# A change to a kernel

A Trainium2 kernel in raw Bass for eight cores. Each change is traced through the code before it is run; then its result is given, and at the end why.

## The inputs

From the reference program:

~~~python
D_MODEL = 1024
BATCH = 1
SEQ = 512
DEPTH = 1
N_META = 16
EPS = 1e-6
NEG_INF = -1e30
FOX_HEADS = 8
FOX_HEAD_DIM = 64
FOX_BLOCK = 128
FOX_W = FOX_HEADS * FOX_HEAD_DIM
GDN_HEADS = 8
GDN_HEAD_DIM = 128
GDN_CHUNK = 64
GDN_CONV = 4
GDN_W = GDN_HEADS * GDN_HEAD_DIM
N_BRANCH = 2
D_FF = 2816
FFN_CONV = 3
IN_SIZES = [FOX_W, FOX_W, FOX_W, FOX_HEADS,
            GDN_W, GDN_W, GDN_W, GDN_HEADS, GDN_HEADS,
            GDN_W,
            N_BRANCH * D_MODEL]
D_IN = int(sum(IN_SIZES))
IN_SPLIT = [int(c) for c in np.cumsum(IN_SIZES)[:-1]]
kernel_name = "hybrid_fox_gdn_convffn_trunk"
_drawn_inputs = setup_inputs
def setup_inputs(seed: int = 0) -> dict:
    key = jax.random.key(seed)
    ks = jax.random.split(key, 20)
    f32 = jnp.float32
    def nrm(k, shape, scale):
        return jax.random.normal(k, shape, f32) * scale
    dt = jnp.exp(jax.random.uniform(ks[7], (DEPTH, GDN_HEADS), f32, np.log(1e-3), np.log(1e-1)))
    return {
        "x": nrm(ks[0], (BATCH, SEQ, D_MODEL), 1.0),
        "meta_tokens": nrm(ks[1], (N_META, D_MODEL), 1.0),
        "norm1_g": 1.0 + nrm(ks[2], (DEPTH, D_MODEL), 0.02),
        "w_in": nrm(ks[3], (DEPTH, D_MODEL, D_IN), D_MODEL ** -0.5),
        "fox_f_bias": 2.0 + nrm(ks[4], (DEPTH, FOX_HEADS), 0.5),
        "fox_q_norm_g": 1.0 + nrm(ks[5], (DEPTH, FOX_HEAD_DIM), 0.02),
        "fox_k_norm_g": 1.0 + nrm(ks[6], (DEPTH, FOX_HEAD_DIM), 0.02),
        "gdn_conv_w": nrm(ks[8], (DEPTH, GDN_CONV, 3 * GDN_W), GDN_CONV ** -0.5),
        "gdn_a_log": jnp.log(jax.random.uniform(ks[9], (DEPTH, GDN_HEADS), f32, 1.0, 16.0)),
        "gdn_dt_bias": jnp.log(jnp.expm1(dt)),
        "gdn_norm_g": 1.0 + nrm(ks[10], (DEPTH, GDN_HEAD_DIM), 0.02),
        "w_branch_a": nrm(ks[11], (DEPTH, FOX_W, D_MODEL), FOX_W ** -0.5),
        "w_branch_b": nrm(ks[12], (DEPTH, GDN_W, D_MODEL), GDN_W ** -0.5),
        "w_out": nrm(ks[13], (DEPTH, D_MODEL, D_MODEL), D_MODEL ** -0.5),
        "norm2_g": 1.0 + nrm(ks[14], (DEPTH, D_MODEL), 0.02),
        "w_up": nrm(ks[15], (DEPTH, D_MODEL, 2 * D_FF), D_MODEL ** -0.5),
        "ffn_conv_w": nrm(ks[16], (DEPTH, FFN_CONV, 2 * D_FF), FFN_CONV ** -0.5),
        "w_down": nrm(ks[17], (DEPTH, D_FF, D_MODEL), D_FF ** -0.5),
    }
def setup_inputs(seed=0):
    import zlib
    import numpy as np
    out = dict(_drawn_inputs(seed))
    spreads = {}
    factors = {'norm1_g': 4.06,
     'fox_q_norm_g': 8.0,
     'fox_k_norm_g': 8.0,
     'gdn_norm_g': 7.487,
     'norm2_g': 12.74}
    for name, (base, spread) in spreads.items():
        noise = np.random.default_rng([zlib.crc32(name.encode()), seed]).standard_normal(out[name].shape)
        drawn = base * np.exp(spread * noise) if base else spread * noise
        out[name] = __import__('jax').numpy.asarray(drawn.astype(out[name].dtype))
    for name, factor in factors.items():
        out[name] = (out[name] * factor).astype(out[name].dtype)
    return out
~~~

## The kernel

This version passes the check below. Parts that the changes do not touch are left out, as marked.

~~~python
from contextlib import ExitStack
import numpy as np
import concourse.bass as bass
import concourse.mybir as mybir
F32 = mybir.dt.float32
F32R = mybir.dt.float32r
ACT = mybir.ActivationFunctionType
ALU = mybir.AluOpType
AX = mybir.AxisListType
P = 128
CORES = 8
D = 1024
SEQ = 512
N_META = 16
L = SEQ + N_META
HL = L // 2
T = 88
NT = L // T
KD = D // P
EPS = 1e-6
FOX_HEADS, FOX_DIM = 8, 64
FOX_BLOCKS = FOX_HEADS * FOX_DIM // P
# ... lines 23 to 29 left out
O0 = L - OWN
Q_IN = OWN + GDN_TAPS
QI0 = L - Q_IN
# ... lines 33 to 41 left out
R_GRP = 32
# ... lines 43 to 141 left out
SIDE_STEPS = [s for s in STEPS if s[0] in ("first", "k_root", "tok", "q_norm", "fq_norm", "k_norm", "fk_root", "fk_norm", "head_g", "head_b",
                                           "mats", "turn_v", "aqk")]
SIDE_NO = {s: n for n, s in enumerate(SIDE_STEPS)}
UNITS = [("kv" if s[0] == "split" else "own", s[1]) for s in STEPS if s[0] in ("split", "own")] + POST
V_UNITS, M_UNITS = (n // UNIT for n in (NT * FOX_HEADS * FOX_DIM, 2 * NT * ITEM))
V_PLACE, M_PLACE = RING, RING + 1
LATE_UNITS, LATE_PLACES = 4, (RING + 2, RING + 3)
def unit_loads():
    loads = [(n % RING, [u]) for n, u in enumerate(UNITS[:-len(POST)])]
    sizes = [1] * RING + [V_UNITS, M_UNITS] + [LATE_UNITS] * len(LATE_PLACES)
    left, place = list(POST), 0
    while left:
        loads.append((place, left[:sizes[place]]))
        left = left[sizes[place]:]
        place = (place + 1) % len(sizes)
    return loads
LOADS = unit_loads()
PLACE = {u: (place, i) for place, units in LOADS for i, u in enumerate(units)}
LAST_THERE = [([[]] + [units for p, units in LOADS[:n] if p == place])[-1] for n, (place, _) in enumerate(LOADS)]
NTH_LOAD = {u: sum(p == place for p, _ in LOADS[:n + 1]) for n, (place, units) in enumerate(LOADS) for u in units}
MLP = [u for u in POST if u[0] in ("up", "down")]
UP_UNITS = sum(u[0] == "up" for u in MLP)
GROUP = 4 * P
GROUP_UNITS = KD * GROUP // UNIT
GROUPS = 2 * D_FF // GROUP
GROUP_BLOCKS = GROUP // P // 2
MLP_SLOTS = 6
ON_POOL = [m for m in range(len(MLP)) if m % 2]
ON_VECTOR = [m for m in range(len(MLP)) if m not in ON_POOL]
USED_NO = {u: n + 1 for n, u in enumerate([u for u in UNITS if u[0] != "kv" and u not in MLP])}
def side_by_side(widths):
    at, out = 0, {}
    for name, w in widths:
# ... lines 175 to 181 stand in the diff
                              ("fq_gain", 1), ("fk_gain", 1),
                              ("gdn_taps", GDN_TAPS * 2 * HEADS), ("q_taps", GDN_TAPS * HEADS),
                              ("ffn_taps", FFN_TAPS * 2 * FF_BLOCKS)])
def build_trunk(nc, x_t, w_small, w_units, params, consts, selects, mask, tri, tri_solved, out_t):
    ctx = ExitStack()
    with ctx:
        def sb(scope, name, shape, dt=F32):
            return scope.enter_context(nc.sbuf_tensor(name, shape, dt))
        sems = {}
        def sem(name):
            if name not in sems:
                sems[name] = ctx.enter_context(nc.semaphore(name))
            return sems[name]
        cst = sb(ctx, "cst", [P, C_COLS])
        prm = sb(ctx, "prm", [P, P_COLS])
        ones = sb(ctx, "ones", [P, P])
        ring = sb(ctx, "ring", [P, RING, UNIT])
        h_own = sb(ctx, "h_own", [P, KD, Q_IN])
        gate = [sb(ctx, f"gate{s}", [P, KD, OWN]) for s in range(2)]
        z = sb(ctx, "z", [P, HEADS, OWN])
        own_sq_flat = sb(ctx, "own_sq", [P, HEADS * OWN + OWN_PAD])
        own_root = sb(ctx, "own_root", [P, HEADS, OWN])
        o_raw = sb(ctx, "o_raw", [P, HEADS, OWN])
        fox_o_flat = sb(ctx, "fox_o", [P, FOX_BLOCKS * OWN + OWN_PAD])
        v_mem = sb(ctx, "v_mem", [P, NT * FOX_HEADS * FOX_DIM])
        m_mem = sb(ctx, "m_mem", [P, 2 * NT * ITEM])
        with ExitStack() as mixing:
            tok = sb(mixing, "tok", [T, NT, S_END])
            a_coef = sb(mixing, "a_coef", [R_END, 2])
            g_end = sb(mixing, "g_end", [P, HEADS, NT])
            fq = sb(mixing, "fq", [P, FOX_BLOCKS, OWN])
            q_in = sb(mixing, "q_in", [P, HEADS, Q_IN])
            q = sb(mixing, "q", [P, HEADS, OWN])
            q_g = sb(mixing, "q_g", [P, HEADS, OWN])
# ... lines 216 to 224 stand in the diff
                x_in = sb(early, "x_in", [P, KD, L])
                sq = sb(early, "sq", [P, 2, L])
                root1 = sb(early, "root1", [P, L])
                h32 = sb(early, "h32", [P, 2, L])
                small_raw = sb(early, "small_raw", [P, KD, R_END])
                small_hi = sb(early, "small_hi", [P, KD, R_END], F32R)
                small_lo = sb(early, "small_lo", [P, KD, R_END], F32R)
                sel_raw = sb(early, "sel_raw", [P, SELECTS, P])
            k_c = sb(mixing, "k_c", [P, HEADS, L])
            v_c = sb(mixing, "v_c", [P, HEADS, L])
            fk = sb(mixing, "fk", [P, FOX_BLOCKS, L])
            with ExitStack() as window:
                h_hi = sb(window, "h_hi", [P, KD, L], F32R)
                h_lo = sb(window, "h_lo", [P, KD, L], F32R)
                w_hi = sb(window, "w_hi", [P, 2, UNIT], F32R)
                w_lo = sb(window, "w_lo", [P, 2, UNIT], F32R)
                conv_in = sb(window, "conv_in", [P, 2, GDN_TAPS - 1 + L])
                work = sb(window, "work", [P, 2, L])
                decay = sb(window, "decay", [T, NT, T])
                conv_out = sb(window, "conv_out", [P, 2, L])
                tanh_out = sb(window, "tanh_out", [P, L])
            inv_t_wide = sb(mixing, "inv_t", [TP, 2, NT, ITEM])
            a_t = sb(mixing, "a_t", [T, HEADS, OWN])
            x_own = sb(mixing, "x_own", [P, KD, OWN])
            x_t_blocks = sb(mixing, "x_t_blocks", [TP, 2, SYSTEMS, TB])
            inv = sb(mixing, "inv", [2 * TB, 2, SYSTEMS, 2 * TB])
            with ExitStack() as attention:
                fq_head = sb(attention, "fq_head", [P, FOX_HEADS, OWN])
                ident_r = sb(attention, "ident_r", [TP, OWN], F32R)
                mask_r = sb(attention, "mask_r", [TP, L], F32R)
                prob = sb(attention, "prob", [OWN, 3, L])
                prob_t = sb(attention, "prob_t", [TP, 2, NT * OWN + OWN_PAD])
                neg_max = sb(attention, "neg_max", [OWN, FOX_HEADS])
                p_sum = sb(attention, "p_sum", [OWN, FOX_HEADS])
                p_rec = sb(attention, "p_rec", [OWN, FOX_HEADS])
            state = sb(mixing, "state", [P, 2, HEADS, DH])
            v_b = sb(mixing, "v_b", [TP, 2, HH, DH])
            k_d = sb(mixing, "k_d", [TP, 2, HH, DH])
            resid = sb(mixing, "resid", [TP, 2, HH, DH])
            u_new = sb(mixing, "u_new", [TP, 2, HH, DH])
# ... lines 265 to 279 left out
        ff_u_lo = sb(ctx, "ff_u_lo", [P, FF_BLOCKS, OUT_TOKENS], F32R)
        mlp_lo = sb(ctx, "mlp_lo", [P, MLP_SLOTS, UNIT], F32R)
        ps = ctx.enter_context(nc.psum_tensor("ps", [P, 8, 512], F32))
        v_tok = v_mem[0:TP, :].rearrange("p (t c) -> p t c", t=NT)
        st = [m_mem[0:R_END, i * L:(i + 1) * L] for i in range(4)]
        stat = m_mem[0:S_END, 4 * L:5 * L]
        f_sum, nf_sum = (m_mem[0:R_GRP, i * L:(i + 1) * L] for i in (5, 6))
        m_t = m_mem[0:T, :].rearrange("p (h c j t) -> p h c j t", h=2, c=NT, j=HH)
        UNIT_PLACES = [ring[:, i, :] for i in range(RING)] + [v_mem[:, :], m_mem[:, :]]
        UNIT_PLACES += [late[:, i, :] for i in range(len(LATE_PLACES))]
        def blocks_of(buf, n, w=OWN):
            return buf[:, 0:n * w].rearrange("p (j t) -> p j t", t=w)
        own_sq, fox_o = blocks_of(own_sq_flat, HEADS), blocks_of(fox_o_flat, FOX_BLOCKS)
        fq_root = own_sq[:, FOX_BLOCKS:2 * FOX_BLOCKS, :]
        ob, mixed = (blocks_of(b, KD) for b in (ob_flat, mixed_flat))
        def const(name, rows=P, cols=P):
            return cst[0:rows, CONST[name]:CONST[name] + cols]
        def param(name, i=0, rows=P):
            return prm[0:rows, PARAM[name] + i:PARAM[name] + i + 1]
        def pair(a, rows=P):
            return ps[0:rows, 2 * a:2 * a + 2, 0:HL]
        SIDE = 3
        def halves(ap):
            return ap.rearrange("p (h n) -> p h n", h=2)
        def tiles_of(ap, w):
            return ap.rearrange("p h (t c) -> p h t c", c=w)
        def chunks(ap):
            return ap.rearrange("p (h t) c -> p h t c", h=2)
        def own_pair(a, rows=P):
            return ps[0:rows, 2 * a:2 * a + 2, 0:BANK_BLOCKS * OWN]
        def own_halves(ap):
            return ap.rearrange("p (h j) t -> p h (j t)", h=2)
        def flat(ap):
# ... lines 313 to 319 stand in the diff
            return UNIT_PLACES[place][:, at:at + P]
        def wait_loaded(engine, unit):
            engine.wait_ge(sem(f"w_loaded{PLACE[unit][0]}"), 16 * NTH_LOAD[unit])
        SIDE_READY, SIDE_FREE = sem("side_ready"), sem("side_free")
        TAKEN = [sem("taken0"), sem("taken1")]
        UNIT_USED = sem("unit_used")
        def blocks_of_group(g):
            return range(g * GROUP_BLOCKS, (g + 1) * GROUP_BLOCKS) if 0 <= g < GROUPS else ()
        def wait_low(engine, m):
            if m in ON_POOL:
                engine.wait_ge(sem("w_lo"), len(KV) + ON_POOL.index(m) + 1)
            else:
                engine.wait_ge(sem("w_lo_mlp"), ON_VECTOR.index(m) + 1)
        def input_low(engine, ops, k):
            engine.wait_ge(sem("n1_hi"), k + 1)
            ops.tensor_tensor(h_lo[:, k, :], h32[:, k % 2, :], h_hi[:, k, :].bitcast(F32), ALU.subtract
                              ).then_inc(sem(f"n1_lo{k % 2}"), 1)
        def taps_over_tokens(i):
            at = PARAM["q_taps"] + i * HEADS
            return prm[:, at:at + HEADS].unsqueeze(2).broadcast_to([P, HEADS, OWN])
        mask_raw = x_own[0:OWN, :, :].rearrange("p k t -> p (k t)")
        lanes = [b[0:LANES, :, :].rearrange("p a t -> p (a t)")[:, 0:TB * TB].rearrange("p (s t) -> p s t", t=TB)
                 for b in (conv_out, work)]
        merge_mx = state[0:TP, :, :, :].rearrange("p s h d -> p (s h d)")[:, 0:2 * MERGE * 2 * TB].rearrange(
            "p (s w) -> p s w", s=2)
        def outer(half, j, rows, cols):
            at = j % 2 * (TB * TB // 4)
            buf = decay.rearrange("p n t -> p (n t)") if half else tanh_out
            return buf[0:LANES, at:at + rows * cols].rearrange("p (s t) -> p s t", t=cols)
        def solve(engine, ops, half, j):
            b, cols = lanes[half], TB - 1 - j
            product, rest = outer(half, j, j, cols), b[:, 0:j, j + 1:]
            if j == 1:
# ... lines 353 to 362 left out
        def inv_t_block(half, systems, rows, cols):
            cs = slice(systems.start // HH, systems.stop // HH)
            return inv_t_wide[rows, half, cs, 0:HH * T].rearrange("p c (j t) -> p c j t", j=HH)[:, :, :, cols]
# ... lines 366 to 371 left out
        def inv_t_of(half, c, rows=T):
            return inv_t_wide[0:rows, half, c, 0:HH * T].rearrange("p (j t) -> p j t", j=HH)
# ... lines 374 to 378 left out
            engine.wait_ge(sem("w_hi"), len(KV) + m + 1)
# ... lines 380 to 383 left out
        def _(sp):
# ... lines 385 to 396 left out
                                 ).then_inc(sem(f"x_t_loaded{half}"), 16)
            at = 0
            for n, (place, units) in enumerate(LOADS):
                if POST[2] in units:
                    from_lanes(0)
                if POST[RING] in units:
                    from_lanes(1)
                for last in LAST_THERE[n]:
                    if last in MLP:
                        wait_low(sp, MLP.index(last))
                    elif last[0] == "kv":
                        sp.wait_ge(sem("w_lo"), last[1] + 1)
                    else:
                        sp.wait_ge(UNIT_USED, USED_NO[last])
                if place == M_PLACE and not LAST_THERE[n]:
                    sp.wait_ge(sem("seen_third"), len(MERGES))
                if place in LATE_PLACES and not LAST_THERE[n]:
                    sp.wait_ge(sem("o_raw"), 2)
                if place == V_PLACE and not LAST_THERE[n]:
                    sp.wait_ge(sem("fox_taken"), 1)
                there = UNIT_PLACES[place][:, 0:len(units) * UNIT].rearrange("p (u w) -> p u w", w=UNIT)
                sp.dma_start(there, w_units[at:at + len(units)].rearrange("u p w -> p u w")
                             ).then_inc(sem(f"w_loaded{place}"), 16)
                at += len(units)
            for part in range(2):
                sp.wait_ge(sem(f"y_ready{part}"), 1)
                sp.dma_start(out_t[:, part * D // 2:(part + 1) * D // 2], y_out[:, part, :]).then_inc(sem("stored"), 16)
            sp.wait_ge(sem("stored"), 32)
        @block.gpsimd
        def _(pool):
            pool.dma_start(prm[:], params).then_inc(sem("params_loaded"), 16)
            pool.wait_ge(sem(f"x_loaded{X_PARTS - 1}"), 16)
            pool.dma_start(cst[:], consts).then_inc(sem("const_loaded"), 16)
# ... lines 430 to 435 stand in the diff
                pool.wait_ge(sem("w_hi"), u + 1)
                slot = PLACE[("kv", u)][0]
                nc.gpsimd.tensor_tensor(w_lo[:, u % 2, :], ring[:, slot, :], w_hi[:, u % 2, :].bitcast(F32),
                                        ALU.subtract).then_inc(sem("w_lo"), 1)
                if u == 1:
                    for k in range(1, KD, 2):
                        input_low(pool, nc.gpsimd, k)
                if u == len(KV) - 4:
                    pool.wait_ge(SIDE_FREE, SIDE_NO[("mats", HEADS - 1)] + 1)
                    pool.wait_ge(sem("decay_own"), HEADS)
                    nc.gpsimd.memset(work[:], 0.0).then_inc(sem("lanes_zeroed1"), 1)
                if u >= len(KV) - 3:
                    pool.wait_ge(sem("w_lo"), u + 1)
                    for j in range(1, SOLVE + 1):
                        if solve_after(j) == u:
                            solve(pool, nc.gpsimd, 1, j)
                    if u < len(KV) - 1:
                        pool.wait_ge(sem("solved1"), POOL_SOLVES * (u - len(KV) + 4))
            pool.wait_ge(SIDE_FREE, len(SIDE_STEPS))
            pool.wait_ge(sem("solved1"), SOLVE)
            nc.gpsimd.memset(inv[0:TB, :, :, TB:], 0.0).then_inc(sem("inv_zeroed"), 1)
            pool.wait_ge(sem("inv_zeroed"), 1)
            nc.gpsimd.memset(inv_t_wide[:], 0.0).then_inc(sem("inv_zeroed"), 1)
            pool.wait_ge(sem("mask_r"), 3)
            pool.dma_start(x_own[:], x_t[:, :, O0:]).then_inc(sem("x_own"), 16)
            pool.wait_ge(sem("inv_zeroed"), 2)
            pool.wait_ge(sem("fox_taken"), 1)
            pool.wait_ge(sem("tri_stored"), 32)
            for buf in (v_b, k_d, resid, u_new):
                nc.gpsimd.memset(buf[:], 0.0).then_inc(sem("rec_zeroed"), 1)
            pool.wait_ge(sem("rec_zeroed"), 4)
            for m in ON_POOL:
                split_low(pool, nc.gpsimd, m).then_inc(sem("w_lo"), 1)
        @block.tensor
        def _(pe):
# ... lines 471 to 479 left out
            def window_sums(stationary, buf, out, first=True, last=True):
                for half in range(2):
                    mm = nc.tensor.matmul(out[:, half, :], stationary, buf[:, half * HL:(half + 1) * HL],
                                          start=first, stop=last)
                return mm
# ... lines 485 to 488 left out
            def first(_):
                pe.wait_ge(sem("ones"), 1)
                for half in range(2):
                    pe.wait_ge(sem("n1_added"), 2 * KD - 1 + half)
                    nc.tensor.matmul(pair(0)[:, half, :], ones[:], root1[:, half * HL:(half + 1) * HL],
                                     start=True, stop=True).then_inc(sem("n1_sum"), 1)
                pe.wait_ge(sem("small_lo"), 1)
                pe.wait_ge(sem("w_lo"), 1)
                for k in range(KD):
                    pe.wait_ge(sem(f"n1_lo{k % 2}"), k // 2 + 1)
                    logits = split_products(pair(SIDE, R_END), SMALL_PARTS, 0, k, k == 0, k == KD - 1)
                    if k == KD - 1:
                        logits.then_inc(SIDE_READY, 1)
                    mm = split_products(pair(0), UNIT_PARTS, 0, k, k == 0, k == KD - 1)
                mm.then_inc(sem("kv_done"), 1)
            def kv(u, part):
                if part == 0:
                    pe.wait_ge(sem("w_lo"), u + 1)
                    if u >= 2:
                        pe.wait_ge(TAKEN[u % 2], u // 2)
                for k in range(part * KD // 4, (part + 1) * KD // 4):
                    mm = split_products(pair(u % 2), UNIT_PARTS, u % 2, k, k == 0, k == KD - 1)
                if part == 3:
                    mm.then_inc(sem("kv_done"), 1)
            def own_products(out, unit, x, tiles, at=0):
                for k in range(tiles):
                    mm = nc.tensor.matmul(out, unit_tile(unit, at + k), x[:, k, :], start=(k == 0),
                                          stop=(k == tiles - 1))
                return mm
            def own(i):
                group, j = divmod(i, BANK_BLOCKS)
                if j == 0 and group >= 2:
                    pe.wait_ge(sem("own_taken"), group - 1)
                wait_loaded(pe, ("own", i))
                wide = OWN_UNITS[i][0] == "gq"
                w = Q_IN if wide else OWN
                own_products(ps[:, 4 + group % 2, j * w:(j + 1) * w], ("own", i), h_own[:, :, Q_IN - w:], KD
                             ).then_inc(UNIT_USED, 1)
            def k_sum(i):
                pe.wait_ge(sem("k_sq"), i + 1)
                if i == 0:
# ... lines 530 to 536 stand in the diff
                pe.wait_ge(sem("stat_rows"), 4)
                for t in range(NT):
                    mm = nc.tensor.transpose(ps[0:T, 6 + t // 3, (t % 3) * S_END:(t % 3 + 1) * S_END],
                                             stat[:, t * T:(t + 1) * T], const("ident"))
                mm.then_inc(SIDE_READY, 1)
            def q_norm(_):
                side_use(("q_norm", 0))
                pe.wait_ge(sem("q_sq"), 1)
                for half in range(2):
                    mm = nc.tensor.matmul(own_pair(SIDE)[:, half, :], ones[:], own_halves(own_sq)[:, half, :],
                                          start=True, stop=True)
                mm.then_inc(SIDE_READY, 1)
            def fq_norm(_):
                side_use(("fq_norm", 0))
                pe.wait_ge(sem("q_sq"), 2)
# ... lines 552 to 557 stand in the diff
                mm.then_inc(SIDE_READY, 1)
            def k_norm(i):
# ... lines 560 to 587 stand in the diff
                    at = slice(t * T, (t + 1) * T)
                    mm = nc.tensor.matmul(ps[0:T, 6 + t // 3, (t % 3) * T:(t % 3 + 1) * T], k_c[:, m, at],
                                          work[:, m % 2, at], start=True, stop=True)
                mm.then_inc(SIDE_READY, 1)
            def turn_v(b):
                side_use(("turn_v", b))
                u = FIRST_FV + b
                pe.wait_ge(TAKEN[u % 2], u // 2 + 1)
                for t in range(NT):
                    mm = nc.tensor.transpose(ps[0:T, 6 + t // 3, (t % 3) * P:(t % 3 + 1) * P],
                                             conv_in[:, b % 2, GDN_TAPS - 1 + t * T:GDN_TAPS - 1 + (t + 1) * T],
                                             const("ident"))
                mm.then_inc(SIDE_READY, 1)
            def aqk(_):
                side_use(("aqk", 0))
                pe.wait_ge(sem("q_normed"), 1)
                for m in range(HEADS):
                    mm = nc.tensor.matmul(ps[0:T, 6 + m // HH, (m % HH) * OWN:(m % HH + 1) * OWN],
                                          k_c[:, m, (NT - 1) * T:], q[:, m, :], start=True, stop=True)
                mm.then_inc(SIDE_READY, 1)
            do = dict(first=first, kv=kv, own=own, k_sum=k_sum, tok=tok_turn, q_norm=q_norm, fq_norm=fq_norm,
                      k_norm=k_norm, fk_sum=fk_sum, fk_norm=fk_norm, head_g=head_g, head_b=head_b, mats=mats,
                      turn_v=turn_v)
            for step, *args in STEPS:
                if step in do:
                    do[step](*args)
            def scores(h):
                if h >= 2:
                    pe.wait_ge(sem("prob_ready"), h - 1)
                for half in range(2):
                    o = ps[0:OWN, 2 * (h % 2) + half, 0:HL]
                    at = slice(half * HL, (half + 1) * HL)
                    nc.tensor.matmul(o, fq_head[:, h, :], fk[:, h // 2, at], start=True, stop=False)
                    nc.tensor.matmul(o, sel_r[:, h, 0:OWN], nf_hl[:, at], start=False, stop=False)
                    mm = nc.tensor.matmul(o, ident_r[:], mask_r[:, at], start=False, stop=True)
                mm.then_inc(sem("scored"), 1)
            def turn_probs(h):
# ... lines 625 to 627 left out
                for t in range(NT):
                    mm = nc.tensor.transpose(ps[0:T, 4, t * OWN:(t + 1) * OWN], prob[:, h % 3, t * T:(t + 1) * T],
                                             const("ident", OWN, OWN))
                mm.then_inc(sem("prob_turned"), 1)
            def weigh_values(h):
                pe.wait_ge(sem("prob_t"), h + 1)
                r0 = FOX_DIM * (h % 2)
                o = ps[r0:r0 + FOX_DIM, 5, (h // 2) * OWN:(h // 2) * OWN + WIDE]
                for t in range(NT):
                    mm = nc.tensor.matmul(o, v_tok[:, t, h * FOX_DIM:(h + 1) * FOX_DIM],
# ... lines 638 to 705 left out
            def turn_block(n, which):
# ... lines 707 to 709 left out
                for j in range(HH):
                    mm = nc.tensor.transpose(ps[0:T, 4 + which, j * P:(j + 1) * P],
                                             (k_c if which else v_c)[:, half * HH + j, c * T:(c + 1) * T],
                                             const("ident"))
# ... lines 714 to 795 left out
            def mlp_products(out, m, x, at, first, last):
# ... lines 797 to 800 left out
                return nc.tensor.matmul(out, lo, w_hi_at, start=False, stop=last)
            def turn_up(g):
# ... lines 803 to 805 left out
                for j in range(GROUP // P):
                    mm = nc.tensor.transpose(ps[:, 2 + g % 2, j * OWN:(j + 1) * OWN], up_tok[:, g % 2, j * P:(j + 1) * P],
                                             const("ident", OWN, OWN))
# ... lines 809 to 815 left out
            for m, (kind, n) in enumerate(MLP):
# ... lines 817 to 827 left out
                else:
# ... lines 829 to 832 left out
                    if n == 0:
                        for j in range(KD):
                            nc.tensor.matmul(ps[0:OUT_TOKENS, 4 + j // BANK_BLOCKS, j % BANK_BLOCKS * P:
                                                (j % BANK_BLOCKS + 1) * P], x_res[:, j, FFN_TAPS - 1:], const("ident"),
# ... lines 837 to 843 left out
        def _(act):
# ... lines 845 to 849 left out
                nc.scalar.copy(w_hi[:, u % 2, :], ring[:, slot, :]).then_inc(sem("w_hi"), 1)
            def first(_):
# ... lines 852 to 860 left out
                for half in range(2):
                    act.wait_ge(sem("n1_sum"), half + 1)
                    nc.scalar.activation(root1[:, half * HL:(half + 1) * HL], pair(0)[:, half, :], ACT.Sqrt,
# ... lines 864 to 871 left out
                nc.scalar.copy(sel_r[:], sel_raw[:]).then_inc(sem("selects"), 1)
            def gates_a(_):
# ... lines 874 to 878 left out
                nc.scalar.activation(a_coef[:, 0:1], param("a_log", rows=R_END), ACT.Exp).then_inc(sem("coef"), 1)
                act.wait_ge(sem("stat_steps"), 2)
                nc.scalar.activation(st[1][:], st[2][:], ACT.Ln, bias=1.0).then_inc(sem("stat_steps"), 1)
            def split_rows(src, dst, base, name):
                nc.scalar.copy(dst[base:base + R_GRP, :], src).then_inc(sem(name), 1)
            def gates_d(_):
# ... lines 885 to 888 left out
                split_rows(stat[0:R_B, :], g_hl, 0, "g_split")
                split_rows(stat[R_B:R_G, :], b_hl, R_GRP, "b_split")
                act.wait_ge(sem("f_tile"), NT + 1)
                split_rows(nf_sum[:], nf_hl, 0, "nf_split")
            def take(u):
# ... lines 894 to 904 left out
                nc.scalar.copy(halves(dst), pair(u % 2)).then_inc(TAKEN[u % 2], 1)
# ... lines 906 to 910 left out
            def k_sq(i):
# ... lines 912 to 914 left out
                nc.scalar.activation(work[:, i % 2, :], k_c[:, i, :], ACT.Square).then_inc(sem("k_sq"), 1)
            def fk_sq(first):
                for b in range(first, first + 2):
# ... lines 918 to 923 left out
                    nc.scalar.activation(work[:, b % 2, :], fk[:, b, :], ACT.Square).then_inc(sem("fk_sq"), 1)
            def key_root(step, scale):
                act.wait_ge(SIDE_READY, SIDE_NO[step] + 1)
                nc.scalar.activation(halves(n_root[:]), pair(SIDE, R_GRP), ACT.Sqrt, bias=param("eps", rows=R_GRP),
                                     scale=scale).then_inc(SIDE_FREE, 1)
            def k_root(_):
                key_root(("k_root", 0), 1.0)
                act.wait_ge(sem("k_rec"), 1)
                split_rows(n_root[:], n_hl, 0, "n_split")
            def fk_root(_):
                act.wait_ge(sem("n_split"), 2)
                key_root(("fk_root", 0), 1.0 / FOX_DIM)
            def fk_split(_):
                act.wait_ge(sem("k_rec"), 3)
                act.wait_ge(SIDE_READY, SIDE_NO[("k_norm", HEADS - 1)] + 1)
                split_rows(n_root[:], n_hl, 0, "n_split")
# ... lines 940 to 959 left out
            def q_norm(_):
                act.wait_ge(SIDE_READY, SIDE_NO[("q_norm", 0)] + 1)
                nc.scalar.activation(own_halves(own_root[:]), own_pair(SIDE), ACT.Sqrt, bias=param("q_bias"),
# ... lines 963 to 971 left out
            def head_g(m):
                act.wait_ge(SIDE_READY, SIDE_NO[("head_g", m)] + 1)
                nc.scalar.activation(e_own[:, m, :], ps[:, 7, O0 - HL:HL], ACT.Exp)
                nc.scalar.activation(halves(g_end[:, m, :]), pair(SIDE)[:, :, T - 1::T], ACT.Exp
# ... lines 976 to 997 left out
            def fox_in(_):
                act.wait_ge(sem("w_lo"), len(KV))
                nc.scalar.copy(ident_r[:], const("ident", TP, OWN)).then_inc(sem("mask_r"), 1)
# ... lines 1001 to 1010 left out
            def exponentials(h):
# ... lines 1012 to 1014 left out
                nc.scalar.activation(halves(prob[:, h % 3, :]), pair(h % 2, OWN), ACT.Exp, bias=neg_max[:, h:h + 1],
# ... lines 1016 to 1031 left out
            for half in range(2):
                act.wait_ge(sem("x_t"), half + 1)
                for rows in (B0, B1, B2):
                    nc.scalar.copy(inv_t_block(half, slice(0, SYSTEMS), rows, rows),
                                   by_system(x_t_blocks[rows, half, :, 0:rows.stop - rows.start])
                                   ).then_inc(sem("inv_t"), 1)
                for change, rows, cols in (("change_second", B0, B1), ("change_third", B01, B2)):
                    for n in range(half * HALF_MERGES, (half + 1) * HALF_MERGES):
                        act.wait_ge(sem(change), n + 1)
                        size = cols.stop - cols.start
                        nc.scalar.activation(inv_t_block(half, MERGES[n][1], rows, cols),
                                             by_system(ps[rows, 2 + n % 2, 0:MERGE * size].rearrange(
# ... lines 1044 to 1073 left out
                               ).then_inc(sem("w_hi"), 1)
# ... lines 1075 to 1081 left out
            for m in range(len(MLP)):
                g, i = divmod(m, GROUP_UNITS)
                if m == 2:
                    act.wait_ge(sem("n2_sum"), 1)
                    nc.scalar.activation(r_norm2[:], ps[0:OWN, 6, 0:1], ACT.Sqrt, bias=param("eps", rows=OWN),
# ... lines 1087 to 1111 left out
        def _(dve):
# ... lines 1113 to 1115 left out
            def first(_):
# ... lines 1117 to 1146 left out
                nc.vector.memset(nf_hl[2 * R_GRP:P, :].bitcast(F32), 0.0).then_inc(sem("mask_r"), 1)
                nc.vector.memset(conv_in[:, :, 0:GDN_TAPS - 1], 0.0).then_inc(sem("pads"), 1)
            def stat_in(_):
# ... lines 1150 to 1152 left out
                nc.vector.tensor_scalar(halves(st[0][:]), pair(SIDE, R_END), param("stat_bias", rows=R_END),
                                        param("stat_sign", rows=R_END), ALU.add, ALU.mult).then_inc(SIDE_FREE, 1)
            def split_rows(src, dst, hi, lo, name, wait):
                dve.wait_ge(sem(name), wait)
                nc.vector.tensor_tensor(dst[lo:lo + R_GRP, :], src, dst[hi:hi + R_GRP, :].bitcast(F32),
# ... lines 1158 to 1193 left out
            def gates_d(_):
                nc.vector.tensor_copy(f_sum[:, 0:T], st_sum[0:R_GRP, 0:T]).then_inc(sem("f_tile"), 1)
                for t in range(1, NT):
                    dve.wait_ge(sem("f_tile"), t)
                    nc.vector.tensor_scalar(f_sum[:, t * T:(t + 1) * T], st_sum[0:R_GRP, t * T:(t + 1) * T],
# ... lines 1199 to 1201 left out
            def gates_e(_):
# ... lines 1203 to 1206 left out
                split_rows(stat[0:R_B, :], g_hl, 0, R_GRP, "g_split", 1)
                split_rows(stat[R_B:R_G, :], b_hl, R_GRP, 0, "b_split", 1)
                split_rows(nf_sum[:], nf_hl, 0, R_GRP, "nf_split", 1)
# ... lines 1210 to 1221 left out
            def taps(b, some):
                for i in some:
                    at = GDN_TAPS - 1 - i
                    tap = param("gdn_taps", b * GDN_TAPS + at)
                    src = conv_in[:, b % 2, at:at + L]
# ... lines 1227 to 1241 left out
            def k_root(_):
                dve.wait_ge(SIDE_FREE, SIDE_NO[("k_root", 0)] + 1)
                nc.vector.reciprocal(n_root[:], n_root[:]).then_inc(sem("k_rec"), 1)
                split_rows(n_root[:], n_hl, 0, R_GRP, "n_split", 1)
# ... lines 1246 to 1249 left out
            def fk_split(_):
                split_rows(n_root[:], n_hl, 0, R_GRP, "n_split", 3)
# ... lines 1252 to 1282 left out
            def k_norm(i):
                dve.wait_ge(SIDE_READY, SIDE_NO[("k_norm", i)] + 1)
                nc.vector.tensor_tensor(halves(k_c[:, i, :]), halves(k_c[:, i, :]), pair(SIDE), ALU.mult
                                        ).then_inc(SIDE_FREE, 1)
            def fk_norm(b):
                dve.wait_ge(SIDE_READY, SIDE_NO[("fk_norm", b)] + 1)
                nc.vector.scalar_tensor_tensor(halves(fk[:, b, :]), halves(fk[:, b, :]), param("fk_gain"), pair(SIDE),
                                               ALU.mult, ALU.mult).then_inc(SIDE_FREE, 1)
            def head_g(m):
# ... lines 1292 to 1294 left out
                nc.vector.tensor_tensor(chunks(decay[:]),
                                        chunks(tok[:, :, m:m + 1].broadcast_to([T, NT, T])),
                                        tiles_of(pair(SIDE, T), T), ALU.subtract).then_inc(SIDE_FREE, 1)
            def head_b(m):
                dve.wait_ge(SIDE_READY, SIDE_NO[("head_b", m)] + 1)
                nc.vector.tensor_tensor(halves(work[:, m % 2, :]), pair(SIDE), halves(k_c[:, m, :]), ALU.mult
                                        ).then_inc(SIDE_FREE, 1)
            def mats(m):
# ... lines 1303 to 1306 left out
                nc.vector.tensor_tensor(chunks(m_t[:, m // HH, :, m % HH, :]), tiles_of(pair(SIDE, T), T), chunks(decay[:]),
# ... lines 1308 to 1315 left out
            def aqk(_):
                dve.wait_ge(SIDE_READY, SIDE_NO[("aqk", 0)] + 1)
                dve.wait_ge(sem("decay_own"), HEADS)
                nc.vector.tensor_tensor(own_halves(a_t[:]), own_pair(SIDE, T), own_halves(decay_own[:]), ALU.mult
# ... lines 1320 to 1323 left out
            def fox_in(_):
# ... lines 1325 to 1329 left out
                for side in range(2):
                    rows = slice(side * FOX_DIM, (side + 1) * FOX_DIM)
                    nc.vector.tensor_copy(fq_head[rows, side::2, :], fq[rows, :, :]).then_inc(sem("fq_head"), 1)
# ... lines 1333 to 1340 left out
            def take_solved(half):
# ... lines 1342 to 1347 left out
                for rows in (B0, B1):
                    nc.vector.transpose(inv[rows, half, :, rows], x_t_blocks[rows, half, :, :]
                                        ).then_inc(sem("x_turned"), 1)
            for n in range(FOX_HEADS + 1):
                if n < FOX_HEADS:
                    dve.wait_ge(sem("scored"), n + 1)
                    nc.vector.tensor_reduce(neg_max[:, n:n + 1], pair(n % 2, OWN), AX.XY, ALU.max, negate=True
# ... lines 1355 to 1501 left out
                        if i == 0:
                            nc.vector.tensor_scalar(o, src, tap, None, ALU.mult).then_inc(sem(name), 1)
                        else:
                            dve.wait_ge(sem(name), b * FFN_TAPS + i)
                            nc.vector.scalar_tensor_tensor(o, src, tap, o, ALU.mult, ALU.add).then_inc(sem(name), 1)
            for m in range(len(MLP)):
                g, i = divmod(m, GROUP_UNITS)
                if m == 2:
                    dve.wait_ge(sem("n2_rooted"), 1)
                    nc.vector.reciprocal(r_norm2[:], r_norm2[:]).then_inc(sem("n2_rooted"), 1)
                if i == 1 and blocks_of_group(g - 1):
                    dve.wait_ge(sem("up_turned"), g)
                    for b in blocks_of_group(g - 1):
                        convolve(g - 1, b)
                if i == 3:
                    for b in blocks_of_group(g - 2):
                        dve.wait_ge(sem("ff_silu"), b + 1)
                        dve.wait_ge(sem("ff_v"), (b + 1) * FFN_TAPS)
                        nc.vector.tensor_tensor(ff_u[:, b, :], ff_silu[:, b % 4, :], ff_conv[:, b % 4, 1, :], ALU.mult
                                                ).then_inc(sem("ff_u"), 1)
                if i == 2:
                    for b in blocks_of_group(g - 4):
                        dve.wait_ge(sem("ff_u_hi"), b + 1)
                        nc.vector.tensor_tensor(ff_u_lo[:, b, :], ff_u[:, b, :], ff_u_hi[:, b, :].bitcast(F32),
                                                ALU.subtract).then_inc(sem("ff_u_lo"), 1)
                if m + MLP_SLOTS < len(MLP):
                    split_mlp(m + MLP_SLOTS)
            dve.wait_ge(sem("kv_done"), len(KV) + len(MLP))
            nc.vector.tensor_copy(y_out[:, 1, :], ps[0:OUT_TOKENS, 5, :]).then_inc(sem("y_ready1"), 1)
def constants():
    c = np.zeros((P, C_COLS), np.float32)
    def put(name, value):
        c[:value.shape[0], CONST[name]:CONST[name] + value.shape[1]] = value
# ... lines 1535 to 1542 stand in the diff
def row_selections():
    s = np.zeros((P, SELECTS, P), np.float32)
    for base in (0, R_GRP):
        for n in range(HEADS):
            s[base + n, n] = 1
    return s
def lay_out(inputs):
    a = {k: np.asarray(v) for k, v in inputs.items()}
    tokens = np.concatenate([a["meta_tokens"], a["x"][0]])
    w_in = a["w_in"][0]
    fox_w, gdn_w = FOX_HEADS * FOX_DIM, HEADS * DH
    o_f = 3 * fox_w
    o_g = o_f + FOX_HEADS
    o_b = o_g + 3 * gdn_w
    o_z = o_b + 2 * HEADS
    o_gate = o_z + gdn_w
    def rows(w):
        return w.reshape(-1, P, w.shape[1]).transpose(1, 0, 2)
    def in_cols(at):
        return rows(w_in[:, at:at + P]).reshape(P, UNIT)
    first_col = {"fq": 0, "fk": fox_w, "fv": 2 * fox_w, "gq": o_g, "k": o_g + gdn_w, "v": o_g + 2 * gdn_w, "z": o_z,
                 "ga": o_gate, "gb": o_gate + D}
    branch_a, branch_b, w_out = rows(a["w_branch_a"][0]), rows(a["w_branch_b"][0]), rows(a["w_out"][0])
    w_up, w_down = rows(a["w_up"][0]), rows(a["w_down"][0])
    up_groups = (w_up.reshape(P, KD, 2, GROUPS, GROUP_BLOCKS, P).transpose(0, 3, 1, 4, 2, 5)
                 .reshape(P, GROUPS * GROUP_UNITS, UNIT))
    def unit(kind, n):
        if kind in ("kv", "own"):
            what, j = (KV if kind == "kv" else OWN_UNITS)[n]
            return in_cols(first_col[what] + j * P)
        if kind == "a":
            return np.concatenate([branch_a[:, :, j * P:(j + 1) * P] for j in (2 * n, 2 * n + 1)], 1).reshape(P, UNIT)
        if kind == "b":
# ... lines 1576 to 1581 left out
    w_units = np.stack([unit(*u) for u in UNITS])
    small = np.zeros((D, R_END), w_in.dtype)
# ... lines 1584 to 1586 left out
    prm = np.zeros((P, P_COLS), np.float32)
    def put(name, value, i=0, rows_at=0):
        prm[rows_at:rows_at + value.shape[0], PARAM[name] + i:PARAM[name] + i + value.shape[1]] = value
    put("norm1", a["norm1_g"][0].reshape(KD, P).T)
    put("norm2", a["norm2_g"][0].reshape(KD, P).T)
    put("gdn_norm", a["gdn_norm_g"][0][:, None])
    put("stat_bias", a["fox_f_bias"][0][:, None], rows_at=R_F)
    put("stat_bias", a["gdn_dt_bias"][0][:, None], rows_at=R_G)
    for at, sign in ((R_F, -1), (R_B, -1), (R_G, 1)):
        put("stat_sign", np.full((HEADS, 1), sign, np.float32), rows_at=at)
    put("a_log", a["gdn_a_log"][0][:, None], rows_at=R_G)
    put("eps", np.full((P, 1), EPS, np.float32))
    put("q_bias", np.full((P, 1), EPS * DH, np.float32))
    put("fq_bias", np.full((P, 1), EPS * FOX_DIM, np.float32))
    for name, key in (("fq_gain", "fox_q_norm_g"), ("fk_gain", "fox_k_norm_g")):
        put(name, np.concatenate([a[key][0], a[key][0]])[:, None])
    taps = a["gdn_conv_w"][0]
    for n in range(2 * HEADS):
        put("gdn_taps", taps[:, gdn_w + n * DH:gdn_w + (n + 1) * DH].T, GDN_TAPS * n)
    for i in range(GDN_TAPS):
        put("q_taps", taps[i, 0:gdn_w].reshape(HEADS, DH).T, i * HEADS)
    for b in range(FF_BLOCKS):
        for side in range(2):
            c = side * D_FF + b * P
            put("ffn_taps", a["ffn_conv_w"][0][:, c:c + P].T, FFN_TAPS * (2 * b + side))
    shared = {"w_small": np.ascontiguousarray(rows(small)), "w_units": w_units, "params": prm,
              "consts": constants(), "selects": row_selections()}
    cores = []
    for core in range(CORES):
        end = N_META + (core + 1) * OUT_TOKENS
        x = np.zeros((L, D), tokens.dtype)
        x[L - end:] = tokens[:end]
        query, key = np.arange(O0, L)[:, None], np.arange(L)[None, :]
        seen = (key <= query) & (key >= L - end)
        cores.append({"x_t": np.ascontiguousarray(x.T.reshape(KD, P, L).transpose(1, 0, 2)), **shared,
                      "mask": np.where(seen, np.float32(0), np.float32(-1e30))})
    return cores
def kernel(**inputs):
# ... lines 1625 to 1629 left out
    args = [nc.dram_tensor(f"in_{k}", maps[0][f"in_{k}"].shape, mybir.dt.from_np(maps[0][f"in_{k}"].dtype),
# ... lines 1631 to 1637 left out
    return np.ascontiguousarray(np.concatenate(y)[None])
~~~

## The check

Each version is built for the chip and then run in the instruction-level simulator with its race detector on. The run must end, and the outputs must be finite and agree with the reference within bounds. A version can fail by a data race, a semaphore race, a deadlock, NaN or inf, wrong values, a read of memory that it has not written, or a refusal by the build. The simulator fills memory that was never written with NaN and refuses most reads of bytes that still belong to an earlier tile. The race detector takes semaphore waits and drains, with what follows from them, as order. Queue order serves between TensorE's matmuls and transposes, except in the row-tile case below; on another engine it does not order a compute instruction's write after an earlier compute instruction's read, whatever the distance. It also counts as data races, when nothing orders them, two engines on one PSUM bank and 32-partition quadrant, reads included; two matmuls from different row tiles of one tiling mode into one bank and quadrant; and two Pool instructions in which different Q7 cores both read or both write the same 16 partitions, the cores being counted from each operand's start partition. A wait on an engine's compute instruction covers its earlier compute instructions. Most reads of SBUF or PSUM bytes last written under another tensor's name are refused, padding included.

## Change 1, to the kernel above

~~~diff
--- before.py
+++ after.py
@@ -175,7 +175,7 @@
         out[name] = at
         at += w
     return out, at
-CONST, C_COLS = side_by_side([("ident", P), ("ones64", P), ("row_of", 2 * R_GRP), ("row_of64", 2 * R_GRP),
+CONST, C_COLS = side_by_side([("ident", P), ("ones64", P), ("row_of", R_GRP + P), ("row_of64", R_GRP + P),
                               ("incl", T), ("incl_block", TB)])
 PARAM, P_COLS = side_by_side([("norm1", KD), ("norm2", KD), ("gdn_norm", 1), ("stat_bias", 1), ("stat_sign", 1),
                               ("a_log", 1), ("eps", 1), ("q_bias", 1), ("fq_bias", 1),
@@ -216,9 +216,9 @@
             e_own = q_in[:, :, 0:OWN]
             decay_own = sb(mixing, "decay_own", [T, HEADS, OWN])
             nf_hl = sb(mixing, "nf_hl", [P, L], F32R)
-            g_hl = sb(mixing, "g_hl", [2 * R_GRP, L], F32R)
-            b_hl = sb(mixing, "b_hl", [2 * R_GRP, L], F32R)
-            n_hl = sb(mixing, "n_hl", [2 * R_GRP, L], F32R)
+            g_hl = sb(mixing, "g_hl", [P, L], F32R)
+            b_hl = sb(mixing, "b_hl", [P, L], F32R)
+            n_hl = sb(mixing, "n_hl", [P, L], F32R)
             sel_r = sb(mixing, "sel_r", [P, SELECTS, P], F32R)
             n_root = sb(mixing, "n_root", [R_GRP, L])
             with ExitStack() as early:
@@ -313,7 +313,7 @@
             return ap.rearrange("p j t -> p (j t)")
         def row_of(n, name="row_of"):
             at = CONST[name] + R_GRP - 1 - n
-            return cst[:, at:at + R_GRP]
+            return cst[:, at:at + P]
         def unit_tile(unit, k):
             place, i = PLACE[unit]
             at = i * UNIT + k * P
@@ -430,6 +430,9 @@
             pool.dma_start(sel_raw[:], selects).then_inc(sem("selects_loaded"), 16)
             nc.gpsimd.memset(v_tok[64:TP, :, :], 0.0).then_inc(sem("v_tok_zeroed"), 1)
             pool.wait_ge(sem("v_tok_zeroed"), 1)
+            for rows in (n_hl, g_hl, b_hl):
+                nc.gpsimd.memset(rows[2 * R_GRP:P, :].bitcast(F32), 0.0).then_inc(sem("rows_zeroed"), 1)
+            pool.wait_ge(sem("rows_zeroed"), 3)
             def solve_after(j):
                 return min(len(KV) - 3 + (j - 1) // POOL_SOLVES, len(KV) - 1)
             for u in range(len(KV)):
@@ -530,7 +533,7 @@
                     side_use(("k_root", 0))
                     pe.wait_ge(sem("const_loaded"), 16)
                 last = i == HEADS - 1
-                mm = window_sums(row_of(i), work[:, i % 2, :], pair(SIDE, R_GRP), i == 0, last)
+                mm = window_sums(row_of(i), work[:, i % 2, :], pair(SIDE), i == 0, last)
                 mm.then_inc(SIDE_READY if last else sem("k_sum"), 1)
             def tok_turn(_):
                 side_use(("tok", 0))
@@ -552,6 +555,7 @@
                 nc.tensor.matmul(ps[:, 6, 0:FOX_BLOCKS * OWN], const("ones64"), flat(own_sq[:, 0:FOX_BLOCKS, :]),
                                  start=True, stop=True).then_inc(SIDE_READY, 1)
             def spread(select, rows):
+                pe.wait_ge(sem("rows_zeroed"), 3)
                 for half in range(2):
                     mm = nc.tensor.matmul(ps[:, 6 + half, 0:HL], select, rows[:, half * HL:(half + 1) * HL],
                                           start=True, stop=True)
@@ -560,28 +564,28 @@
                 side_use(("k_norm", i))
                 pe.wait_ge(sem("n_split"), 2)
                 pe.wait_ge(sem("selects"), 1)
-                spread(sel_r[0:2 * R_GRP, i, :], n_hl)
+                spread(sel_r[:, i, :], n_hl)
             def fk_sum(first):
                 if first == 0:
                     side_use(("fk_root", 0))
                 for b in range(first, first + 2):
                     pe.wait_ge(sem("fk_sq"), b + 1)
-                    mm = window_sums(row_of(2 * b, "row_of64"), work[:, b % 2, :], pair(SIDE, R_GRP), b == 0,
+                    mm = window_sums(row_of(2 * b, "row_of64"), work[:, b % 2, :], pair(SIDE), b == 0,
                                      b == FOX_BLOCKS - 1)
                     mm.then_inc(SIDE_READY if b == FOX_BLOCKS - 1 else sem("fk_sum"), 1)
             def fk_norm(b):
                 side_use(("fk_norm", b))
                 pe.wait_ge(sem("n_split"), 4)
                 at = 2 * b * P + P - FOX_DIM
-                spread(sel_r[0:2 * R_GRP, :, :].rearrange("p n c -> p (n c)")[:, at:at + P], n_hl)
+                spread(sel_r[:].rearrange("p n c -> p (n c)")[:, at:at + P], n_hl)
             def head_g(m):
                 side_use(("head_g", m))
                 pe.wait_ge(sem("g_split"), 2)
-                spread(sel_r[0:2 * R_GRP, m, :], g_hl)
+                spread(sel_r[:, m, :], g_hl)
             def head_b(m):
                 side_use(("head_b", m))
                 pe.wait_ge(sem("b_split"), 2)
-                spread(sel_r[0:2 * R_GRP, m, :], b_hl)
+                spread(sel_r[:, m, :], b_hl)
             def mats(m):
                 side_use(("mats", m))
                 for t in range(NT):
@@ -1535,8 +1539,8 @@
     r, k = np.arange(T)[:, None], np.arange(T)[None, :]
     put("ident", np.eye(P, dtype=np.float32))
     put("ones64", np.eye(2, dtype=np.float32).repeat(FOX_DIM, 0).repeat(FOX_DIM, 1))
-    put("row_of", np.eye(1, 2 * R_GRP, R_GRP - 1, dtype=np.float32).repeat(P, 0))
-    put("row_of64", np.eye(2, 2 * R_GRP, R_GRP - 1, dtype=np.float32).repeat(FOX_DIM, 0))
+    put("row_of", np.eye(1, R_GRP + P, R_GRP - 1, dtype=np.float32).repeat(P, 0))
+    put("row_of64", np.eye(2, R_GRP + P, R_GRP - 1, dtype=np.float32).repeat(FOX_DIM, 0))
     put("incl", (r <= k).astype(np.float32))
     put("incl_block", (np.arange(TP)[:, None] % TB <= np.arange(TB)[None, :]).astype(np.float32))
     return c
~~~

### Trace

1. The diff, hunk by hunk.
- Constants: "row_of" and "row_of64" go from 64 to 160 columns each, so `C_COLS`, `cst` and the later offsets grow.
- `g_hl`, `b_hl`, `n_hl` go from 64 to 128 partitions.
- `row_of(n)` returns 128 columns instead of 32.
- Pool: three memsets of rows 64 to 127, new semaphore `rows_zeroed`, and a wait for 3.
- `k_sum` and `fk_sum`: the output is `pair(SIDE)`, partitions 0 to 127 of banks 6 and 7, instead of 0 to 31.
- `spread`: a new PE wait on `rows_zeroed`; the selector and rows operands cover 128 partitions in `k_norm`, `fk_norm`, `head_g`, `head_b`.
- `constants()`: the two `np.eye` widths become 160.

2. Constant contents and indices. `np.eye(1, 160, 31)` repeated 128 times has a one in column 31 of every row. `row_of(n)` starts at 31 - n. For n=0 it takes columns 31 to 158, with the one in local column 0. For n=3 it takes 28 to 155, local column 3. For n=7 it takes 24 to 151, local column 7. All stay inside 160, and each slice has exactly one non-zero column. Output row n gets the sum and rows 8 to 127 get zero, as intended.

`np.eye(2, 160, 31)` has row 0 at column 31 and row 1 at column 32, each repeated 64 times. `row_of(2 * b, "row_of64")` for b=0 starts at 31: local column 0 for the low half, 1 for the high half. For b=3 it starts at 25: local columns 6 and 7. The upper end is 153. The DRAM array takes its width from `C_COLS`, and `put` uses `CONST`, so offsets of "incl" and "incl_block" move together on both sides.

3. Does widening the sums collide with anything in banks 6 and 7? Previously only quadrant 0 was written; now all four are. `kv` writes `pair(u % 2)`, banks 0 to 3. `own` writes banks 4 and 5. The users of banks 6 and 7 at this stage are the `SIDE_STEPS`, and `k_sum(0)` calls `side_use(("k_root", 0))`. The body of `side_use` is not printed, but its argument and the `SIDE_FREE` increments show one ticket per step. The release by an ACT or DVE reader precedes the next writer. A ticket covers the banks as a whole, so upper quadrants need nothing extra.

Could another side step fall between `k_sum(0)` and `k_sum(7)`? A step numbered after k_root would need k_root freed first, which requires the last sum, so PE would already be stuck. A step numbered earlier must be done before `k_sum(0)`. The narrow version depended on the same exclusion, as those steps also write quadrant 0.

4. Accumulation bits. With `start` on i=0, each half's matmul clears its bank over the four written quadrants and overwrites. For i=1 to 7 the same 264 columns accumulate in all quadrants. The two halves are in separate banks. The next user begins with `start=True`, which clears bits over its quadrants, so stale bits in upper quadrants do no harm. `key_root` reads `pair(SIDE, R_GRP)`, rows 0 to 31 only, all of them written.

5. Who writes each operand row of `spread`? For `n_hl`, ACT writes rows 0 to 31 with `split_rows(n_root[:], n_hl, 0, ...)`, and DVE writes 32 to 63 by `lo=R_GRP`. `g_hl` has the same split. `b_hl` has the high part at 32 and the low at 0. Rows 64 to 127 get the Pool memset under the tensors' own names. `sel_r` is copied whole from `sel_raw`, which is loaded whole from `selects`. `row_selections` starts from zeros of `[P, SELECTS, P]`, with ones only in rows n and 32+n. The added contraction terms are therefore 0 times 0, with no NaN from unwritten memory.

6. Order of those reads. Every `spread` starts with `pe.wait_ge(sem("rows_zeroed"), 3)`. Three memsets each add 1, nothing else increments the semaphore and nothing clears it, so 3 means all are complete. The existing waits on `n_split`, `g_split` and `b_split` cover the lower rows. For `fk_norm`, ACT and DVE rewrite rows 0 to 63 only; `fk_split` waits for the last `k_norm` products, and rows 64 to 127 are never rewritten. Does PE waiting on Pool make a cycle? Pool's memsets depend on x loading and its own `v_tok_zeroed`, and the first w_lo comes after them. None of the printed waits ahead depends on a `spread`.

7. Pool cores. The new operands start at partition 64, so cores 0 to 3 serve 64 to 127, whereas an instruction starting at 0 serves them with cores 4 to 7. That would be a race if adjacent and unordered. The preceding memset of `v_tok[64:TP]` also starts at 64 and is waited on. The three new ones share a core mapping and touch different tensors. Before `w_lo` subtracts, which start at 0, `pool.wait_ge(sem("rows_zeroed"), 3)` stands. The Trainium skill, GPSIMD Engine Reference, asks for a completion wait between such instructions, and it is there.

8. Legality. A 64-partition memset at start 64 into SBUF has no PSUM operand. The `.bitcast(F32)` zero fill of an F32R tensor has the same operand form as the `nf_hl` fill, and zero is exact in any rounding. Stationary operands are 128 by 128 and moving ones 264 columns, within one bank. The fk_norm slice for b=3 starts at 6*128+64 = 832 and ends at 960. All matmuls here now use the full row tile, so no pair from different row tiles appears.

9. Overlays. The three tensors are allocated in `mixing` before `early`, so `early`, `window` and `attention` do not share their bytes. Tensors placed after `mixing` may reuse them; that code is partly left out. The same PE instructions read them last, and the memsets precede those reads, so existing orders after the spreads carry over to the new rows.

10. Space. Making 64-row tensors 128 rows high costs nothing, as bytes are reserved on all partitions. `cst` gains 192 columns, 768 bytes. Is there room? The window phase looks heavy. `h_hi` and `h_lo` take 33,792 bytes, `w_hi` and `w_lo` take 16,384 if `UNIT` is 1024, and `k_c`, `v_c`, `fk` take 42,240. Also `conv_in`, `work`, `decay`, `conv_out`, `tanh_out` are 16,920. `RING`, the pads and the exact `ITEM` are left out, so the total cannot be formed. The phase may lie near the limit, so a refusal remains possible but is not shown.

11. Weighing. No printed line gives a race, an unwritten read or a wrong index. The riskiest new access is PE's read of rows 64 to 127 of `n_hl`, `g_hl`, `b_hl`; it is closed by the memsets and `pe.wait_ge(sem("rows_zeroed"), 3)` inside `spread`. The remaining doubt is the 768 bytes of space. The forecast is a pass.

Verdict before the run: it passes the check (chance of passing: 86 in 100).

### Result

The version passed the check.

## Why change 1 passed

A near version failed with a data race:

~~~text
RaceCondition: Serialization hazard (Pool instruction with Q7 core 0 writing SBUF partitions 64-79 then Pool instruction with Q7 core 4 writing SBUF partitions 64-79): the earlier instruction is Pool instruction #11 and engine Pool is only synchronized with Pool instructions through #8 when the current instruction issues; two Q7 cores both reading, or both writing, the same 16 SBUF partitions at the same time can corrupt data and hang the Pool engine (seen on trn2 hardware). Make the Pool engine wait for the earlier instruction's completion before it issues the current one.
Earlier instruction:
[cut]
~~~

From that version to this one:

~~~diff
--- before.py
+++ after.py
@@ -433,4 +433,5 @@
             for rows in (n_hl, g_hl, b_hl):
                 nc.gpsimd.memset(rows[2 * R_GRP:P, :].bitcast(F32), 0.0).then_inc(sem("rows_zeroed"), 1)
+            pool.wait_ge(sem("rows_zeroed"), 3)
             def solve_after(j):
                 return min(len(KV) - 3 + (j - 1) // POOL_SOLVES, len(KV) - 1)
~~~

The place most easily broken is Pool's own queue. Each added `nc.gpsimd.memset(rows[2 * R_GRP:P, :].bitcast(F32), 0.0)` starts at partition 64, so Q7 core 0 writes partitions 64-79. The first `w_lo` subtraction starts at partition 0, so core 4 writes the same partitions. The tensors differ, and the hazard is between cores on 16 partitions, so disjoint bytes do not help.

`pool.wait_ge(sem("rows_zeroed"), 3)` makes Pool wait for all three memsets before it issues that subtraction. The near version lacks only this line. Its message names core 0, then core 4, both writing 64-79, with #11 the earlier instruction and Pool synchronized only through #8. The pair is likely the `b_hl` memset and the first `w_lo` subtraction, with #9 to #11 the three memsets. The same-named wait in `spread` holds PE, not Pool. The deciding rule comes from the check's text and the message. In the kernel before, the preceding start-64 memset of `v_tok` was covered by `pool.wait_ge(sem("v_tok_zeroed"), 1)`.

The data side holds too: rows 64 to 127 of `n_hl`, `g_hl` and `b_hl` are zeroed, and `spread` waits for 3 before reading them.

On a chip. No chip run of this version is shown, and a pass in the simulator leaves that open.

The trace in hindsight. Step 7 decided it: it found the core mapping and the Pool wait. One attribution there is false: the GPSIMD page "asks for a completion wait between such instructions". That page's wait is for a Pool instruction reading partitions a different core wrote in the preceding one; the case of two writes comes from the check's text and the message. Step 2's "The upper end is 153" mixes conventions: beside its inclusive ranges, the b=3 slice ends at column 152, and 153 is the exclusive end. The recounted 768 bytes, 16,920 bytes and 832 to 960 are right. Step 3 rested on the left-out body of `side_use`, step 9 on left-out allocations, step 10 on left-out sizes. The pass settles the doubt about space and shows no conflict there in the simulator.

To carry over. When a change adds Pool instructions whose operands start at a partition other than 0, check that a wait or an explicit drain on Pool itself covers their completion before its next instruction with a different start reads the same 16 partitions that they read, or writes the same 16 partitions that they write, even in another tensor; a wait on the same semaphore by PE does not do this.
